# A change to a kernel

A Trainium2 kernel in raw Bass. Each change is traced through the code before it is run; then its result is given, and at the end why.

## The inputs

From the reference program:

~~~python
D_MODEL = 1024
BATCH = 1
SEQ = 512
DEPTH = 1
CHUNK = 64
LEFT_CHUNKS = 8
BAND = (LEFT_CHUNKS + 1) * CHUNK
N_HEADS = 8
HEAD_DIM = 64
D_ATTN = N_HEADS * HEAD_DIM
D_CONV = 512
CONV_K = 31
MAX_REL = 128
D_FF = 2816
FFN_CONV_K = 3
EPS = 1e-6
NEG_INF = -1e30
IN_WIDTHS = (D_ATTN, D_ATTN, D_ATTN, D_CONV, D_CONV, D_MODEL, D_MODEL)
D_IN = D_ATTN * 3 + D_CONV * 2 + D_MODEL * 2
DEPTH_2 = 2
N_MIXERS = 2
PLE_DIM = 256
NEG_BIG = -1e30
A_HEADS = 16
A_KV_HEADS = 4
A_GROUP = A_HEADS // A_KV_HEADS
A_HEAD_DIM = D_MODEL // A_HEADS
A_WIDTH = A_HEADS * A_HEAD_DIM
A_KV_WIDTH = A_KV_HEADS * A_HEAD_DIM
A_IN = A_WIDTH + 2 * A_KV_WIDTH + A_WIDTH
WINDOW = 128
BLOCK = 128
B_HEADS = 16
B_NOPE = 64
B_ROPE = 32
B_VDIM = 64
B_WIDTH = B_HEADS * B_VDIM
Q_LORA = 384
KV_LORA = 256
B_IN = Q_LORA + KV_LORA + B_ROPE + B_WIDTH
ROPE_THETA = 10000.0
Q_BLOCK = 128
N_A = (DEPTH_2 + 1) // 2
N_B = DEPTH_2 // 2
_drawn_inputs = setup_inputs
def setup_inputs(seed=0):
    out = dict(first_inputs(seed))
    for name, value in second_inputs(seed + 1).items():
        if name != "x":
            out[name + "_2"] = value
    return out
def setup_inputs(seed=0):
    import zlib
    import numpy as np
    out = dict(_drawn_inputs(seed))
    spreads = {}
    factors = {'b_ada': 3.992,
     'b_in': 8.0,
     'b_dw_conv': 8.0,
     'b_conv_ln': 8.0,
     'b_conv_o': 8.0,
     'b_dw_ffn': 8.0,
     'norm_g_2': 4.574,
     'a_sink_2': 64.0,
     'b_q_norm_2': 8.0,
     'b_kv_norm_2': 8.0,
     'ple_norm_g_2': 13.875}
    for name, (base, spread) in spreads.items():
        noise = np.random.default_rng([zlib.crc32(name.encode()), seed]).standard_normal(out[name].shape)
        drawn = base * np.exp(spread * noise) if base else spread * noise
        out[name] = __import__('jax').numpy.asarray(drawn.astype(out[name].dtype))
    for name, factor in factors.items():
        out[name] = (out[name] * factor).astype(out[name].dtype)
    return out
~~~

## The kernel

This version passes the check below. Parts that the changes do not touch are left out, as marked.

~~~python
from contextlib import ExitStack
import numpy as np
import concourse.bass as bass
from concourse import mybir
F32 = mybir.dt.float32
F32R = mybir.dt.float32r
ALU = mybir.AluOpType
ACT = mybir.ActivationFunctionType
AX = mybir.AxisListType
P = 128
TOK = 512
D = 1024
KT = D // P
NT = TOK // P
# ... lines 15 to 29 left out
B_HEADS, B_NOPE, B_ROPE, B_V = 16, 64, 32, 64
Q_LORA, KV_LORA = 384, 256
QT, KVT = Q_LORA // P, KV_LORA // P
PLE = 256
PT_K = PLE // P
# ... lines 35 to 39 left out
WEIGHT_LEAD = 3
LIN = 4
# ... lines 42 to 47 left out
CH = {}
N_CHUNKS = 0
for _name, _n in STAGES:
    CH[_name] = N_CHUNKS
# ... lines 52 to 64 left out
for _name, _count in (("pre_mix", KT), ("conv", CT), ("mix", KT), ("pre_ffn", KT), ("down", KT), ("norm_a", KT), ("a_out", KT),
                      ("a_gate", KT), ("lora", QT + KVT), ("b_out", KT), ("b_gate", KT)):
# ... lines 67 to 69 left out
def head_order():
    order = []
    for pair in range(A_KV // 2):
        for j in range(A_GROUP):
            order += [2 * pair * A_GROUP + j, (2 * pair + 1) * A_GROUP + j]
    return order
def mla_pieces(h, t):
    pieces = []
    if h % 2 == 0 and t >= 1:
        pieces.append(("q", h + 2, t - 1, t))
    if h % 2 == 1 and t <= 1:
        pieces.append(("k", h + 1, t, t + 1))
    if h % 2 == 1 and t >= 2:
        pieces.append(("q", h + 2, t - 2, t - 1))
    if h % 2 == 0 and t == 0:
        pieces.append(("q", h + 1, QT - 1, QT))
    pieces = [p for p in pieces if p[1] < 8 and not (h == 0 and t == 0)]
    if t >= 1 and 1 <= h <= 8:
        pieces.append(("o", h - 1, t - 1, t))
    if t == 0 and h >= 2:
# ... lines 90 to 96 stand in the diff
                order.append((kind, h))
    return order
def build(nc, t_x, t_w, t_ada, t_vecs, t_ident, t_rope, t_rope_k, t_rel, t_alibi, t_sink, t_p, out):
    with ExitStack() as ctx:
        base0 = [None]
        def sb(name, shape, dt=F32):
            return ctx.enter_context(nc.sbuf_tensor(name, shape, dt))
        def sem(name):
            return ctx.enter_context(nc.semaphore(name))
# ... lines 106 to 123 left out
        tmp = sb("tmp", [P, 2, TOK])
        col = sb("col", [P, 3, 4])
        rcol = sb("rcol", [P, NT])
# ... lines 127 to 163 left out
        va_hi, va_lo = at("va_hi", 40, [P, NT, 256], F32R), at("va_lo", 44, [P, NT, 256], F32R)
# ... lines 165 to 172 left out
        p_raw = at("p_raw", 88, [P, PT_K, TOK])
        p_hi, p_lo = at("p_hi", 92, [P, PT_K, TOK], F32R), at("p_lo", 96, [P, PT_K, TOK], F32R)
        gs2 = at("gs2", 72, [P, 2, TOK])
        vb_hi, vb_lo = at("vb_hi", 0, [P, NT, TOK], F32R), at("vb_lo", 8, [P, NT, TOK], F32R)
        z3 = at("z3", 32, [P, KT, TOK])
        cq_hi, cq_lo = at("cq_hi", 48, [P, QT, TOK], F32R), at("cq_lo", 54, [P, QT, TOK], F32R)
        ck_hi, ck_lo = at("ck_hi", 60, [P, KVT, TOK], F32R), at("ck_lo", 64, [P, KVT, TOK], F32R)
# ... lines 180 to 191 left out
        ps = ctx.enter_context(nc.psum_tensor("ps", [P, 8, TOK], F32))
        consts_in, x_in, rel_in, sink_in = sem("consts_in"), sem("x_in"), [sem(f"rel_in{i}") for i in range(2)], sem("sink_in")
        alibi_in, p_in, out_done = [sem(f"alibi_in{i}") for i in range(2)], sem("p_in"), sem("out_done")
# ... lines 195 to 205 left out
        tmp_w, hi_done = sem("tmp_w"), sem("hi_done")
        lin_done = sem("lin_done")
# ... lines 208 to 216 left out
        R = h_ready
# ... lines 218 to 220 left out
        evicted = []
        def plan(n, s, start=0, per=1):
            first = len(evicted)
            evicted.extend((s, start + per * (j + 1)) for j in range(n))
            return first
        LT = {}
# ... lines 227 to 231 left out
        LT["qk"] = plan(8, R["qk"])
        LT["v"] = plan(NT, R["v"])
        LT["gates"] = plan(2 * KT, R["gate_sig"])
        LT["o1"] = len(evicted)
        for i in range(H1 // 2):
            evicted += [(R["o1_half"], i + 1), (R["o1"], i + 1)]
        LT["ac"] = plan(2 * KT, R["gate_a"])
        LT["mix"] = plan(KT, R["y_f"])
        up_free = 2
        LT["up"] = len(evicted)
        for i in range(FT):
            evicted += [(R["u_val"], up_free + i + 1), (R["u_gate"], up_free + i + 1)]
        n_up = len(evicted)
        LT["a_q"] = plan(KT, R["q_a"])
        LT["a_k"] = plan(2, R["k_a"])
        LT["a_z"] = plan(KT, R["z_t"])
        LT["a_v"] = plan(NT, R["v_a"])
        LT["o2"] = len(evicted)
        for i in range(A_HEADS // 2):
            evicted += [(R["o2_half"], i + 1), (o_full, i + 1)]
        for l, s in (("a", 0), ("b", KT)):
            if l == "b":
                LT["b_c"] = len(evicted)
# ... lines 255 to 266 stand in the diff
            LT[l + "_gate"] = plan(KT, R["gt"], s)
        class Attn:
            def __init__(self, heads, n0, rows, q, k, vv, pbuf, pt, spans, lin, over_keys):
                self.heads, self.n0, self.rows, self.q, self.k, self.v = heads, n0, rows, q, k, vv
                self.p, self.pt, self.spans, self.lin, self.over_keys = pbuf, pt, spans, lin, over_keys
                self.p_at = 1 if pbuf is p2 else 0
        def half(h):
# ... lines 274 to 279 left out
        attn1 = Attn(H1, 0, half, lambda h: (qk_hi[half(h), h // 2, :], qk_lo[half(h), h // 2, :]),
                     lambda h: (qk_hi[half(h), 4 + h // 2, :], qk_lo[half(h), 4 + h // 2, :]),
                     lambda h, s: (v_hi[:, s, P * (h // 2):P * (h // 2) + P], v_lo[:, s, P * (h // 2):P * (h // 2) + P]),
                     p1, (pt1_hi, pt1_lo), causal, lambda h: LT["o1"] + h, [[(0, 0, 2), (1, 1, 2)], [(0, 2, 4), (1, 2, 4), (2, 2, 4), (3, 3, 4)]])
        attn2 = Attn(A_HEADS, n1, half, lambda h: (b_hi[half(h), h // 2, :], b_lo[half(h), h // 2, :]),
                     lambda h: (ka_hi[half(h), h // 8, :], ka_lo[half(h), h // 8, :]),
                     lambda h, s: (va_hi[:, s, P * (h // 8):P * (h // 8) + P], va_lo[:, s, P * (h // 8):P * (h // 8) + P]),
                     p2, (pt2_hi, pt2_lo), band, lambda h: LT["o2"] + h, [[(0, 0, 2), (1, 0, 2), (2, 1, 2)], [(2, 2, 4), (3, 2, 4), (1, 2, 3)]])
        def mla(hf):
            order = mla_tiles()
# ... lines 290 to 300 left out
        def chunks_of(name, tiles, per=1, first=None):
# ... lines 302 to 316 left out
        for hf in range(2):
# ... lines 318 to 339 left out
        def _(pool):
# ... lines 341 to 394 left out
            for u in range(16):
                if u == 0:
                    pool.wait_ge(lin_done, LT["o1"] + H1)
# ... lines 398 to 410 left out
            def pair_lo(pair, hi, lo, i, first, ready):
                pool.wait_ge(o_hi, first + i + 1)
                pool.tensor_tensor(lo[:, i, :], pair[:, i % 2, :], hi[:, i, :].bitcast(F32), ALU.subtract).then_inc(ready, 1)
                pool.wait_ge(ready, i + 1)
            for layer in range(2):
# ... lines 416 to 426 left out
                else:
                    for g in range(16):
                        pool.wait_ge(R["q_t"], g + 1)
# ... lines 430 to 444 left out
                pool.dma_start(p_raw[:, :, :], t_p[layer]).then_inc(p_in, 16)
# ... lines 446 to 449 left out
        def _(pe):
# ... lines 451 to 465 left out
            def tiles(name, n, src, ready=None, base=0, kt=KT, per=1, between=None):
                for f in range(n):
                    o = free_bank(LT[name] + f)
                    w = weights(CH[name] + f // per)
                    for k in range(kt):
                        if ready is not None:
                            pe.wait_ge(ready, base + k + 1)
                        m = mm3(o, cols(w, P * (f % per * kt + k)), (src[0][:, k, :], src[1][:, k, :]), k == 0, k == kt - 1)
                    m.then_inc(lin_done, 1)
                    if between is not None:
                        between(f)
            def token_tiles(tile, chunk, n_chunks, src, width, kt, base_step, skip=False):
                banks = [free_bank(tile + t) for t in range(NT)]
                per = kt // n_chunks
                for j in range(n_chunks):
                    w = weights(chunk + j)
                    for kk in range(per):
                        k = j * per + kk
                        for t in range(NT):
                            m = mm3(banks[t][:, 0:width], (src[0][:, k, P * t:P * t + P], src[1][:, k, P * t:P * t + P]),
                                    cols(w, kk * width, width), k == 0, k == kt - 1)
                            if k == kt - 1:
                                m.then_inc(lin_done, 1)
                            elif kk == per - 1 and t == NT - 1:
                                m.then_inc(v_step, 1)
# ... lines 491 to 494 left out
            def square_sum(k, n):
                if k == 0:
                    begin_event()
                q = squares[0]
                pe.wait_ge(sq_ready, q + 1)
                pe.matmul(ps[:, STAT_BANK, :], ones[:, :], sq[:, q % 2, :], start=(k == 0), stop=(k == n - 1)).then_inc(sq_used, 1)
                squares[0] += 1
            def added_squares(name):
                q = squares[0]
                assert q == SQ[name]
                begin_event()
                pe.wait_ge(sq_used, q + KT - 2)
                pe.matmul(ps[:, STAT_BANK, :], ones[:, :], sq[:, 0, :], start=True, stop=False).then_inc(sq_used, 1)
                pe.wait_ge(sq_ready, q + KT)
                pe.matmul(ps[:, STAT_BANK, :], ones[:, :], sq[:, 1, :], start=False, stop=True).then_inc(sq_used, 1)
                squares[0] += KT
# ... lines 511 to 518 left out
            def scores(a, h, t):
# ... lines 520 to 526 left out
                mm3(ps[:, S_BANK + n % 2, 0:P * (e - b)], cols(q, P * t), cols(k, P * b, P * (e - b)), True, True).then_inc(s_done, 1)
# ... lines 528 to 541 left out
            def values(a, h, part, keys_half=None):
# ... lines 543 to 552 left out
                if keys_half != 0:
                    m.then_inc((v_half, lin_done)[part], 1)
# ... lines 555 to 571 left out
            A, B = (a_hi, a_lo), (b_hi, b_lo)
            pe.wait_ge(ones_set, 1)
            for k in range(KT):
                square_sum(k, KT)
            mod_group(0, acc_a[:, 0, :])
            mod_group(1, acc_a[:, 1, :])
            tiles("glu", 8, A, R["h1"])
            tiles("qk", 8, A)
            token_tiles(LT["v"], CH["v"], 4, A, D_ATTN, KT, 0)
            def conv_norm(f):
                if f == 9:
                    pe.wait_ge(conv_step, CONV_K * (CT - 1))
                    pe.wait_ge(conv_step_p, CONV_K - 1)
                    pe.wait_ge(stat_free, events[0])
# ... lines 586 to 592 stand in the diff
            tiles("gates", 2 * KT, A, between=conv_norm)
            mod_group(2, acc_g)
            pe.wait_ge(mod_ready, 3)
            pe.wait_ge(R["qk"], 8)
# ... lines 597 to 601 left out
            for f in range(KT):
                w = weights(CH["ac"] + f)
                for j, src in enumerate(((qk_hi, qk_lo), (cv_hi, cv_lo))):
# ... lines 605 to 609 left out
                    m.then_inc(lin_done, 1)
            mod_group(4, acc_b)
            tiles("mix", KT, (y_hi, y_lo), R["y"])
            mod_group(5, acc_b)
            added_squares("mix")
            for k in range(KT):
                square_sum(k, KT)
            with pe.Fori(0, FT // 2) as i:
                for j in range(4):
# ... lines 619 to 626 left out
                    m.then_inc(lin_done, 1)
# ... lines 628 to 647 left out
            for k in range(KT):
                if k == 0:
                    pe.wait_ge(R["y_d"], 1)
                square_sum(k, KT)
            pe.wait_ge(R["y_d"], KT)
            for k in range(KT):
                square_sum(k, KT)
            tiles("a_q", KT, A, R["in_a"])
            tiles("a_k", 2, A)
            tiles("a_z", KT, A)
            pe.wait_ge(rs_ready, 6)
            begin_event()
            for t in range(NT):
                m = pe.transpose(ps[:, STAT_BANK, P * t:P * t + P], rs[:, 5 % 3, P * t:P * t + P], ident[:, :])
            m.then_inc(R["rcol_t"], 1)
            token_tiles(LT["a_v"], CH["a_v"], 2, A, 256, KT, 3)
            pe.wait_ge(R["q_a"], KT)
            pe.wait_ge(R["k_a"], 2)
            pe.wait_ge(R["v_a"], NT)
            attention(attn2)
            def rest(l, src, after, o_ready):
                pe.wait_ge(pt_ready, n2 if l == "a" else n2 + 16 * NT)
                pe.wait_ge(o_ready, 8)
                tiles(l + "_out", KT, src)
                added_squares(l + "_out")
# ... lines 673 to 691 stand in the diff
                    if begin == 0:
                        free_bank(tile)
                    for k in range(begin, end):
                        m = mm3(o, cols(w, P * (at + k)), (src[0][:, k, :], src[1][:, k, :]), k == 0, k == n - 1, skip=True)
                    if end == n:
                        m.then_inc(lin_done, 1)
                def queries(h, begin=0, end=QT):
                    project(a.q_lin(h), h, h % 2 * QT, (cq_hi, cq_lo), begin, end, QT)
                def keys(h, begin=0, end=KVT):
                    project(a.k_lin(h), h, 2 * QT, (ck_hi, ck_lo), begin, end, KVT)
                def before(h):
                    pe.wait_ge(R["q_b"], 8 * hf + h + 1)
                    pe.wait_ge(R["k_b"], 8 * hf + h + 1)
                    if h == 0:
                        pe.wait_ge(R["v_b"], NT * (hf + 1))
                def after(h, t):
                    for kind, head, begin, end in mla_pieces(h, t):
                        if kind == "o":
                            values(a, head, begin // 2, begin % 2)
                        else:
# ... lines 712 to 720 stand in the diff
            def split(n):
                if n >= N_CHUNKS:
                    return
                act.wait_ge(w_land[n % RAW], 16 * (n // RAW + 1))
                if n >= SLOTS:
                    act.wait_ge(*used_at[n - SLOTS])
                act.activation(w_hi[:, n % SLOTS, :], w_raw[:, n % RAW, :], ACT.Copy).then_inc(w_hi_done, 1)
            def hi_of_tmp(dst, n=None):
                act.wait_ge(tmp_w, tmps[0] + 1)
                act.activation(dst, tmp[:, tmps[0] % 2, :] if n is None else tmp[:, tmps[0] % 2, 0:n], ACT.Copy).then_inc(hi_done, 1)
                tmps[0] += 1
            def square(src, s, val, added=None):
# ... lines 733 to 736 left out
                slot = q % 2 if added is None else min(added, 1)
                act.activation(sq[:, slot, :], src, ACT.Square).then_inc(sq_ready, 1)
                sqs[0] += 1
            def rsqrt(n):
                act.wait_ge(sq_used, sqs[0])
                act.activation(rs[:, rss[0] % 3, :], ps[:, STAT_BANK, :], ACT.Ln, bias=EPS, scale=1.0 / n).then_inc(stat_free, 1)
# ... lines 743 to 762 left out
            def norms(a, n):
# ... lines 764 to 768 left out
                act.activation(p, p, ACT.Copy, scale=col[:, 2, n % 4:n % 4 + 1]).then_inc(p_ready_act, 1)
            def turn_hi(a, h, t):
# ... lines 771 to 775 left out
                if t == 2 and h:
                    act.wait_ge(lin_done, a.lin(h - 1) + 1)
                act.activation(a.pt[0][:, b:e, P * t:P * t + P],
                               ps[:, T_BANK + n % 2, P * b:P * e].rearrange("p (s q) -> p s q", q=P), ACT.Copy).then_inc(pt_hi_done, 1)
# ... lines 780 to 796 left out
            def pairs_of(pair, hi, first, base):
                def hi_part(i):
                    act.wait_ge(o_full, first + base + i + 1)
                    act.activation(hi[:, base + i, :], pair[:, (base + i) % 2, :], ACT.Copy).then_inc(o_hi, 1)
# ... lines 801 to 809 left out
            for k in range(KT):
                act.wait_ge(tmp_w, tmps[0] + 1)
                act.activation(a_hi[:, k, :], tmp[:, tmps[0] % 2, :], ACT.Identity, bias=mod[:, k:k + 1]).then_inc(hi_done, 1)
                tmps[0] += 1
            for f in range(CT):
                for j in range(2):
                    split(CH["glu"] + 2 * f + j + WEIGHT_LEAD)
                act.wait_ge(lin_done, LT["glu"] + 2 * f + 2)
# ... lines 818 to 821 left out
            def conv_products(n):
                for k in range(prods[0], min(prods[0] + n, CONV_K)):
# ... lines 824 to 827 left out
                    else:
                        if k > 2:
                            act.wait_ge(conv_step_p, k - 2)
                        act.activation(sq[:, k % 2, :], src, ACT.Copy, scale=w).then_inc(conv_prod, 1)
# ... lines 832 to 839 left out
            for t in range(NT):
                act.wait_ge(lin_done, LT["v"] + t + 1)
                act.activation(v_hi[:, t, :], ps[:, (LT["v"] + t) % LIN, :], ACT.Copy).then_inc(hi_done, 1)
            for j in range(2 * KT):
                split(CH["gates"] + j + WEIGHT_LEAD)
                act.wait_ge(lin_done, LT["gates"] + j + 1)
# ... lines 846 to 866 left out
            for k in range(KT):
                act.activation(gate_b[:, k, :], gate_t[:, k, :], ACT.Copy).then_inc(R["gate_sig"], 1)
# ... lines 869 to 879 left out
            for k in range(CT):
                act.activation(cv_hi[:, k, :], c_acc[:, k, :], ACT.Copy).then_inc(hi_done, 1)
# ... lines 882 to 892 left out
            for k in range(KT):
                act.wait_ge(tmp_w, tmps[0] + 1)
                act.activation(a_hi[:, k, :], tmp[:, tmps[0] % 2, :], ACT.Identity,
                               bias=mod[:, 3 * KT + k:3 * KT + k + 1]).then_inc(hi_done, 1)
# ... lines 897 to 901 left out
            with act.Fori(0, FT // 2) as i:
                for pair in range(2):
                    for j in range(2):
# ... lines 905 to 907 left out
                        act.wait_ge(lin_done, i * 4 + (LT["up"] + k))
                        act.activation(w_hi[:, n % SLOTS, :], w_raw[:, n % RAW, :], ACT.Copy).then_inc(w_hi_done, 1)
                    act.wait_ge(tmp_w, i * 2 + (t0 + pair))
                    for j, (c, s, b_at, w_at) in enumerate(((c_val, R["u_val"], 0, 0), (c_gate[:, :], R["u_gate"], FT, FT))):
                        bank = (LT["up"] + 2 * pair + j) % LIN
                        act.wait_ge(lin_done, i * 4 + (LT["up"] + 2 * pair + j + 1))
# ... lines 914 to 916 left out
                        act.activation(u_ff[:, 2 * pair + j, U0:U0 + TOK], ps[:, bank, :], ACT.Copy).then_inc(s, 1)
                    act.wait_ge(R["cf_gate"], i * 4 + (2 * pair + 2))
                    act.activation(gel, c_gate[:, :], ACT.Gelu_apprx_tanh).then_inc(R["gel"], 1)
                    act.wait_ge(tmp_w, i * 2 + (t0 + pair + 1))
                    act.activation(g_hi.rearrange("p k n -> p (k n)")[:, bass.ds(i * (2 * TOK) + pair * TOK, TOK)],
                                   tmp[:, (t0 + pair) % 2, :], ACT.Copy).then_inc(hi_done, 1)
# ... lines 923 to 925 left out
            with act.Fori(0, (FT - 6) // 4) as i:
                for j in range(4):
# ... lines 928 to 930 left out
                    act.activation(w_hi[:, n % SLOTS, :], w_raw[:, n % RAW, :], ACT.Copy).then_inc(w_hi_done, 1)
# ... lines 932 to 936 left out
            def scaled_input(hi, gain, k, s, val, added=None):
                square(x[:, k, :], s, val, added)
                act.activation(hi[:, k, :], x[:, k, :], ACT.Identity, scale=v(gain, k)).then_inc(hi_done, 1)
# ... lines 940 to 954 left out
            for f in range(2):
                split(CH["a_v"] + f + WEIGHT_LEAD)
            evs[0] += 1
            for t in range(NT):
                hi_of_tmp(va_hi[:, t, :], 256)
            act.wait_ge(sink_in, 16)
            attention(attn2, pairs_of(o_pair2, b_hi, 0, 0))
            def rest(l, after, nxt):
                i = 0 if l == "a" else 1
# ... lines 964 to 973 stand in the diff
                    split(CH[l + "_gate"] + k + WEIGHT_LEAD)
                    act.wait_ge(R["gt"], KT * i + k + 1)
                    act.activation(gs2[:, k % 2, :], gs2[:, k % 2, :], ACT.Sigmoid).then_inc(R["gsig"], 1)
                    if nxt is not None:
                        scaled_input(nxt, "norm_b", k, R["x_ple"], KT * i + k + 1, k)
                    else:
# ... lines 980 to 992 stand in the diff
            for k in range(QT + KVT):
                hi_of_tmp(cq_hi[:, k, :] if k < QT else ck_hi[:, k - QT, :])
            for f in range(KT):
                split(CH["b_z"] + f + WEIGHT_LEAD)
                act.wait_ge(R["z_tb"], f + 1)
                if f:
                    act.wait_ge(R["z_b"], f)
                act.activation(zs3[:, :], z3[:, f, :], ACT.Sigmoid).then_inc(R["z_sigb"], 1)
# ... lines 1001 to 1009 stand in the diff
                    if h >= 2:
                        act.wait_ge(s_done, a.n0 + NT * (h - 1))
                    if h % 2:
                        act.wait_ge(R["k_b"], 8 * hf + h)
                    act.activation(k3_hi[0:64, h % 2, :], src, ACT.Copy).then_inc(hi_done, 1)
                def query_hi(h):
                    act.wait_ge(R["q_r"], 8 * hf + h + 1)
                    if h >= 2:
                        act.wait_ge(s_done, a.n0 + NT * (h - 1))
                    act.activation(q3_hi[0:96, h % 2, :], q3_f[0:96, :], ACT.Copy).then_inc(hi_done, 1)
                    if h % 2:
                        split(CH[f"b_h{hf}"] + h // 2 + WEIGHT_LEAD)
# ... lines 1022 to 1025 left out
                    if t == 2 - h % 2 and 1 <= h <= 6:
                        query_hi(h + 1)
                    if t == 2 and h % 2 == 1 and h + 1 < 8:
                        key_hi(h + 1)
# ... lines 1030 to 1035 stand in the diff
        @block.vector
        def _(dve):
            tmps, his, lin, steps, taps, units, rss, evs = [0], [0], [0], [0], [0], [0], [0], [0]
            def split(n):
                if n >= N_CHUNKS:
                    return
                dve.wait_ge(w_hi_done, n + 1)
                dve.tensor_tensor(w_lo[:, n % SLOTS, :], w_raw[:, n % RAW, :], w_hi[:, n % SLOTS, :].bitcast(F32),
                                  ALU.subtract).then_inc(w_lo_done, 1)
# ... lines 1045 to 1048 left out
            def lo(dst, src, hi, ready):
                his[0] += 1
                dve.wait_ge(hi_done, his[0])
                return dve.tensor_tensor(dst, src, hi.bitcast(F32), ALU.subtract).then_inc(ready, 1)
            def tmp_slot():
                tmps[0] += 1
                return tmp[:, (tmps[0] - 1) % 2, :]
            def lo_of_tmp(dst, hi, ready, n=TOK):
                lo(dst, tmp[:, (tmps[0] - 1) % 2, 0:n], hi, ready)
            def bank(tile):
                dve.wait_ge(lin_done, tile + 1)
                return ps[:, tile % LIN, :]
# ... lines 1061 to 1064 left out
            def mod_unit():
# ... lines 1066 to 1068 left out
                slot, turn = (u % 6, u // 6) if late < 0 else (6 + late % len(ada_b), late // len(ada_b))
                src = ada_a[:, u % 6, :] if late < 0 else ada_b[late % len(ada_b)][:, :]
                acc = acc_a[:, u // 8, :] if u < 16 else acc_b[:, :]
                dve.wait_ge(ada_land[slot], 16 * (turn + 1))
                k = u % 8
                if k == 0:
                    if u >= 24:
                        dve.wait_ge(mod_sum, u // 8 + 2)
                    dve.tensor_scalar(acc, src, c_act[:, 0:1], None, ALU.mult).then_inc(ada_used, 1)
                else:
                    dve.wait_ge(ada_used, u)
                    dve.scalar_tensor_tensor(acc, src, c_act[:, k:k + 1], acc, ALU.mult, ALU.add).then_inc(ada_used, 1)
# ... lines 1081 to 1085 left out
            def gain(i, name, grp, add):
                dve.scalar_tensor_tensor(gvec[:, KT * i:KT * i + KT], mod[:, KT * grp:KT * grp + KT], add, v(name, 0, KT),
                                         ALU.add, ALU.mult).then_inc(gains, 1)
            def conv_taps(n):
                for _ in range(n):
                    i = taps[0]
                    if i == CONV_K * (CT - 1):
                        return
                    taps[0] += 1
                    k, f = divmod(i, CT - 1)
                    src, w = u_pad[:, f, k:k + TOK], v("w_dw", k * CT + f)
                    if k == 0:
                        dve.tensor_scalar(c_acc[:, f, :], src, w, v("b_dw", f), ALU.mult, ALU.add).then_inc(conv_step, 1)
                    else:
                        dve.wait_ge(conv_step, i - CT + 2)
                        dve.scalar_tensor_tensor(c_acc[:, f, :], src, w, c_acc[:, f, :], ALU.mult, ALU.add).then_inc(conv_step, 1)
# ... lines 1102 to 1133 left out
            def norms(a, n):
# ... lines 1135 to 1139 left out
                dve.tensor_scalar(p, p, col[:, 2, n % 4:n % 4 + 1], None, ALU.mult).then_inc(p_ready, 1)
# ... lines 1141 to 1168 left out
            def outs_of(a, op, hi, lo_, half_sem, ready, base=0):
                def half_out(h):
# ... lines 1171 to 1174 left out
                    else:
                        m.then_inc(tmp_w, 1)
# ... lines 1177 to 1194 left out
            def modulated(r, i, grp, ready):
                for k in range(KT + 1):
                    if 2 <= k < KT:
                        dve.wait_ge(ready, k - 1)
                    if k < KT:
                        dve.scalar_tensor_tensor(tmp_slot(), x[:, k, :], gvec[:, KT * i + k:KT * i + k + 1], r, ALU.mult,
                                                 ALU.mult).then_inc(tmp_w, 1)
                    if k:
                        his[0] += 1
                        dve.wait_ge(hi_done, his[0])
                        dve.scalar_tensor_tensor(a_lo[:, k - 1, :], tmp[:, (tmps[0] - (2 if k < KT else 1)) % 2, :],
# ... lines 1206 to 1210 left out
            for f in range(CT):
                for j in range(2):
                    split(CH["glu"] + 2 * f + j + WEIGHT_LEAD)
                src = bank(LT["glu"] + 2 * f)
                dve.wait_ge(R["glu_sig"], f + 1)
                dve.scalar_tensor_tensor(u_pad[:, f, PAD:PAD + TOK], src, v("b_in", BI_GA + f), sig[:, :], ALU.add,
                                         ALU.mult).then_inc(R["glu"], 1)
            dve.wait_ge(R["glu"], CT)
            for f in range(8):
                split(CH["qk"] + f + WEIGHT_LEAD)
                src = bank(LT["qk"] + f)
# ... lines 1222 to 1228 stand in the diff
                conv_taps(5)
            for t in range(NT):
                lo(v_lo[:, t, :], bank(LT["v"] + t), v_hi[:, t, :], R["v"])
            def out1(h, rows, dst, src):
                return dve.tensor_scalar(dst, src, vecs[rows, VO["b_in"] + BI_V + h // 2:VO["b_in"] + BI_V + h // 2 + 1], None, ALU.add)
# ... lines 1234 to 1240 stand in the diff
                        dve.scalar_tensor_tensor(c_acc[:, k, :], ps[:, STAT_BANK, :], -1.0 / D_CONV, c_acc[:, k, :], ALU.mult,
                                                 ALU.add).then_inc(R["ln_mean"], 1)
                if j == 13:
                    r = wait_rs()
                    for k in range(CT):
                        dve.tensor_tensor(c_acc[:, k, :], c_acc[:, k, :], r, ALU.mult).then_inc(R["cn"], 1)
                    for k in range(CT):
                        dve.wait_ge(R["cn_sig"], k + 1)
                        dve.tensor_scalar(c_acc[:, k, :], c_acc[:, k, :], v("g_ln", k), v("b_ln", k), ALU.mult, ALU.add).then_inc(R["cn"], 1)
                        dve.wait_ge(R["cn"], CT + k + 1)
                        dve.tensor_tensor(c_acc[:, k, :], c_acc[:, k, :], sq[:, k % 2, :], ALU.mult).then_inc(R["cs"], 1)
            mod_group(2)
            attention(attn1, outs_of(attn1, out1, qk_hi, qk_lo, R["o1_half"], R["o1"]))
            for k in range(CT):
                lo(cv_lo[:, k, :], c_acc[:, k, :], cv_hi[:, k, :], R["cv"])
            mod_group(3)
            for f in range(KT):
                split(CH["ac"] + f + WEIGHT_LEAD)
                t0 = LT["ac"] + 2 * f
                dve.tensor_tensor(gprod[:, 0, :], bank(t0), x[:, f, :], ALU.mult).then_inc(R["gate_a"], 1)
                dve.scalar_tensor_tensor(gprod[:, 1, :], bank(t0 + 1), v("b_conv_o", f), gate_b[:, f, :], ALU.add,
                                         ALU.mult).then_inc(R["gate_a"], 1)
                for _ in range((2, *[1] * (KT - 2), 0)[f]):
                    mod_unit()
                slot = tmp_slot()
                dve.wait_ge(R["gate_a"], 2 * f + 2)
                dve.tensor_tensor(slot, gprod[:, 0, :], gprod[:, 1, :], ALU.add).then_inc(tmp_w, 1)
                lo_of_tmp(y_lo[:, f, :], y_hi[:, f, :], R["y"])
            mod_group(4)
            for k in range(KT):
# ... lines 1271 to 1273 left out
                dve.tensor_copy(y_f[:, k, :], bank(LT["mix"] + k)).then_inc(R["y_f"], 1)
# ... lines 1275 to 1279 left out
            def residual(y, order, i, ready):
# ... lines 1281 to 1283 left out
                for k in range(KT + 1):
                    if k < KT:
                        dve.scalar_tensor_tensor(y[:, k, :], y[:, k, :], gvec[:, KT * i + k:KT * i + k + 1], r, ALU.mult,
                                                 ALU.mult).then_inc(dve_step, 1)
# ... lines 1288 to 1297 left out
            with dve.Fori(0, FT // 2) as i:
                for pair in range(2):
# ... lines 1300 to 1304 left out
                    for tap in (1, 0):
                        for j, (c, s, u_s, w_at) in enumerate(((c_val, R["cf_val"], R["u_val"], 0), (c_gate[:, :], R["cf_gate"], R["u_gate"], FT))):
# ... lines 1307 to 1310 left out
                            dve.scalar_tensor_tensor(c, u_ff[:, 2 * pair + j, tap:tap + TOK],
                                                     vecs[:, bass.ds(i * 2 + (VO["w_dwf"] + tap * 2 * FT + w_at + pair), 1)],
                                                     c, ALU.mult, ALU.add).then_inc(s, 1)
                    dve.wait_ge(R["gel"], i * 2 + (pair + 1))
                    dve.wait_ge(R["cf_val"], i * 4 + (2 * pair + 2))
                    slot = (t0 + pair) % 2
                    dve.tensor_tensor(tmp[:, slot, :], gel, c_val, ALU.mult).then_inc(tmp_w, 1)
                    dve.wait_ge(hi_done, i * 2 + (h0 + pair + 1))
# ... lines 1319 to 1334 left out
            for k in range(KT):
                dve.tensor_copy(y_d[:, KT - 1 - k, :], ps[:, KT - 1 - k, :]).then_inc(R["y_d"], 1)
            dve.wait_ge(R["y_d"], KT)
            def scaled_lo(lo_, hi, gain_, k, s, val, ready):
                his[0] += 1
                dve.wait_ge(s, val)
                dve.wait_ge(hi_done, his[0])
# ... lines 1342 to 1347 left out
            for f in range(KT):
                split(CH["a_q"] + f + WEIGHT_LEAD)
                src = bank(LT["a_q"] + f)
                slot = tmp_slot()
                dve.scalar_tensor_tensor(slot, src, HD ** -0.5, r, ALU.mult, ALU.mult).then_inc(tmp_w, 1)
                lo_of_tmp(b_lo[:, f, :], b_hi[:, f, :], R["q_a"])
            for f in range(2):
                split(CH["a_k"] + f + WEIGHT_LEAD)
                src = bank(LT["a_k"] + f)
                slot = tmp_slot()
                dve.tensor_tensor(slot, src, r, ALU.mult).then_inc(tmp_w, 1)
                lo_of_tmp(ka_lo[:, f, :], ka_hi[:, f, :], R["k_a"])
            def silu_tiles(name, z, sg, t_sem, sig_sem, ready):
                for f in range(KT):
                    split(CH[name] + f + WEIGHT_LEAD)
                    dve.tensor_tensor(z[:, f, :], bank(LT[name] + f), r, ALU.mult).then_inc(t_sem, 1)
                    dve.wait_ge(t_sem, f + 1)
                    dve.wait_ge(sig_sem, f + 1)
                    dve.tensor_tensor(z[:, f, :], z[:, f, :], sg[:, :], ALU.mult).then_inc(ready, 1)
            silu_tiles("a_z", z2, zs, R["z_t"], R["z_sig"], R["z_a"])
            for f in range(2):
                split(CH["a_v"] + f + WEIGHT_LEAD)
# ... lines 1370 to 1380 stand in the diff
            def gated(a, z, pair, half_sem, ready, base=0):
                def half_out(h):
                    rows, i = half(h), base + h // 2
                    if i >= 2 and h % 2 == 0:
                        dve.wait_ge(ready, i - 1)
                    dve.tensor_tensor(pair[rows, i % 2, :], bank(a.lin(h))[rows, :], z[rows, i, :], ALU.mult
# ... lines 1387 to 1389 left out
            def rest(l, after, nxt):
                i = 0 if l == "a" else 1
                if l == "b":
                    dve.wait_ge(w_lo_done, CH["b_out"] + WEIGHT_LEAD)
                for k in range(KT):
# ... lines 1395 to 1405 stand in the diff
                    split(CH[l + "_gate"] + k + WEIGHT_LEAD)
                    g = gs2[:, k % 2, :]
                    dve.tensor_tensor(g, bank(LT[l + "_gate"] + k), r, ALU.mult).then_inc(R["gt"], 1)
                    dve.wait_ge(R["gsig"], KT * i + k + 1)
                    dve.wait_ge(R["pl"], KT * i + k + 1)
                    step(dve.tensor_tensor(pl[:, k, :], pl[:, k, :], g, ALU.mult))
                    dve.tensor_tensor(x[:, k, :], x[:, k, :], pl[:, k, :], ALU.add).then_inc(R["x_ple"], 1)
                    if nxt is not None:
                        scaled_lo(nxt[1], nxt[0], "norm_b", k, R["x_ple"], KT * i + k + 1, R["in_b"])
            rest("a", (a_hi, a_lo), (b_hi, b_lo))
            r = wait_rs()
            for f in range(QT + KVT):
                split(CH["b_c"] + f + WEIGHT_LEAD)
                dve.tensor_tensor(cq_f[:, f, :], bank(LT["b_c"] + f), r, ALU.mult).then_inc(R["cq"], 1)
            split(CH["b_c"] + 5 + WEIGHT_LEAD)
            src = bank(LT["b_c"] + 5)
            dve.tensor_tensor(kr_f[64:128, :], src[64:128, :], r[64:128, :], ALU.mult).then_inc(R["kr"], 1)
            dve.wait_ge(R["kr"], 1)
            dve.wait_ge(R["rope_k"], 16)
            dve.tensor_tensor(kr_r[64:96, :], kr_f[96:128, :], rope_k[96:128, :], ALU.mult)
            step(dve.tensor_tensor(kr_f[64:96, :], kr_f[64:96, :], rope_k[64:96, :], ALU.mult))
            dve.tensor_tensor(kr_f[64:96, :], kr_f[64:96, :], kr_r[64:96, :], ALU.add).then_inc(R["kr_sum"], 1)
            dve.wait_ge(R["kr_sum"], 1)
            for b in range(2):
                lo(k3_lo[64:96, b, :], kr_f[64:96, :], k3_hi[64:96, b, :], R["kr"])
            dve.wait_ge(R["cq"], QT + KVT)
            for part, (n0_, n_, name, hi, lo_) in enumerate(((0, QT, "q_norm", cq_hi, cq_lo), (QT, KVT, "kv_norm", ck_hi, ck_lo))):
                r2 = wait_rs()
                for k in range(n_):
                    slot = tmp_slot()
                    dve.scalar_tensor_tensor(slot, cq_f[:, n0_ + k, :], v(name, k), r2, ALU.mult, ALU.mult).then_inc(tmp_w, 1)
                    lo_of_tmp(lo_[:, k, :], hi[:, k, :], R["cqn"])
            silu_tiles("b_z", z3, zs3, R["z_tb"], R["z_sigb"], R["z_b"])
            for hf in range(2):
# ... lines 1440 to 1447 stand in the diff
                def query(h):
                    src = bank(a.q_lin(h))
                    if hf or h:
                        dve.wait_ge(R["q_b"], 8 * hf + h)
                    dve.tensor_tensor(q3_f[0:96, :], src[0:96, :], rope[0:96, :], ALU.mult)
                    dve.tensor_tensor(q3_r[64:96, :], src[96:128, :], rope[96:128, :], ALU.mult).then_inc(R["q_t"], 1)
                def query_lo(h):
                    lo(q3_lo[0:96, h % 2, :], q3_f[0:96, :], q3_hi[0:96, h % 2, :], R["q_b"])
                def first(h, t):
                    if t == 0 and h % 2 == 0 and 2 <= h <= 6:
                        key_lo(h + 1)
                    if t == 3 - h % 2 and 1 <= h <= 6:
                        query_lo(h + 1)
                    if t == 3 and h % 2 == 1 and h + 1 < 8:
                        key_lo(h + 1)
                def after(h, t):
                    if t == 1 - h % 2 and 1 <= h <= 6:
# ... lines 1465 to 1473 stand in the diff
            for k in range(KT):
                dve.scalar_tensor_tensor(x[:, k, :], x[:, k, :], v("final_g", k), r, ALU.mult, ALU.mult).then_inc(R["fin"], 1)
def _feature_tiles(a):
    t = np.ascontiguousarray(a.T)
# ... lines 1478 to 1480 left out
def _weight_stream(i):
# ... lines 1482 to 1512 left out
    order = head_order()
# ... lines 1514 to 1530 left out
    for half in range(2):
# ... lines 1532 to 1539 left out
def _constants():
    half = B_ROPE // 2
# ... lines 1542 to 1550 left out
def kernel(**inputs):
# ... lines 1552 to 1576 left out
    args = [nc.dram_tensor(n, a.shape, mybir.dt.from_np(a.dtype), kind="ExternalInput").ap() for n, a in arrays.items()]
    args.append(nc.dram_tensor("out_0", (P, KT, TOK), F32, kind="ExternalOutput").ap())
# ... lines 1579 to 1582 left out
~~~

## The check

Each version is built for the chip and then run in the instruction-level simulator with its race detector on. The run must end, and the outputs must be finite and agree with the reference within bounds. A version can fail by a data race, a semaphore race, a deadlock, NaN or inf, wrong values, a read of memory that it has not written, or a refusal by the build. The simulator fills memory that was never written with NaN and refuses most reads of bytes that still belong to an earlier tile. The race detector takes semaphore waits and drains, with what follows from them, as order. Queue order serves between TensorE's matmuls and transposes, except in the row-tile case below; on another engine it does not order a compute instruction's write after an earlier compute instruction's read, whatever the distance. It also counts as data races, when nothing orders them, two engines on one PSUM bank and 32-partition quadrant, reads included; two matmuls from different row tiles of one tiling mode into one bank and quadrant; and two Pool instructions in which different Q7 cores both read or both write the same 16 partitions, the cores being counted from each operand's start partition. A wait on an engine's compute instruction covers its earlier compute instructions. Most reads of SBUF or PSUM bytes last written under another tensor's name are refused, padding included.

## Change 1, to the kernel above

~~~diff
--- before.py
+++ after.py
@@ -90,7 +90,7 @@
         pieces.append(("o", h - 2, 3, 4))
     return pieces
 def mla_tiles():
-    order = [("k", 0), ("q", 0), ("q", 1)]
+    order = [("k", 0), ("q", 0)] + [("v", t) for t in range(NT)] + [("q", 1)]
     for i in range(NT * 8 + NT + 1):
         for kind, h, _, end in mla_pieces(*divmod(i, NT)):
             if end == {"k": KVT, "q": QT, "o": 4}[kind]:
@@ -255,12 +255,13 @@
                 evicted += [(R["cq"], j + 1) for j in range(QT + KVT)] + [(R["kr"], 1)]
                 LT["b_z"] = plan(KT, R["z_tb"])
                 for half in range(2):
-                    LT[f"b_v{half}"] = plan(NT, R["v_b"], NT * half)
                     for kind, h in mla_tiles():
                         g = 8 * half + h
                         if h == 0 and kind == "k":
                             LT[f"b_h{half}"] = len(evicted)
-                        evicted.append({"k": (R["k_b"], g + 2), "q": (R["q_t"], g + 1),
+                        if h == 0 and kind == "v":
+                            LT[f"b_v{half}"] = len(evicted)
+                        evicted.append({"v": (R["v_b"], NT * half + h + 1), "k": (R["k_b"], g + 2), "q": (R["q_t"], g + 1),
                                         "o": (R["o3_half"], g // 2 + 1) if h % 2 == 0 else (o_full, A_HEADS // 2 + g // 2 + 1)}[kind])
             LT[l + "_out"] = plan(KT, R["x_attn"], s)
             LT[l + "_ple"] = plan(KT, R["pl"], s)
@@ -586,7 +587,7 @@
                     for k in range(CT):
                         m = pe.matmul(ps[:, STAT_BANK, :], ones[:, :], c_acc[:, k, :], start=(k == 0), stop=(k == CT - 1))
                     m.then_inc(R["ln_sum"], 1)
-                if f == 11:
+                if f == 12:
                     pe.wait_ge(R["ln_mean"], CT)
                     for k in range(CT):
                         square_sum(k, CT)
@@ -673,19 +674,18 @@
                 base = 0 if l == "a" else PT_K
                 tiles(l + "_ple", KT, (p_hi, p_lo), R["p"], base, kt=PT_K, per=4)
                 tiles(l + "_gate", KT, after, R["in_g"], 0 if l == "a" else KT)
-                added_squares(l + "_gate")
             rest("a", B, A, R["o2"])
-            tiles("b_c", 6, B, R["in_b"])
-            for k in range(QT):
-                square_sum(k, QT)
-            for k in range(KVT):
-                square_sum(k, KVT)
-            tiles("b_z", KT, B)
+            tiles("b_c", 6, B, R["in_b"], between=lambda f: added_squares("a_gate") if f == 0 else None)
+            def lora_norms(f):
+                if f < 2:
+                    n = (QT, KVT)[f]
+                    for k in range(n):
+                        square_sum(k, n)
+            tiles("b_z", KT, B, between=lora_norms)
             pe.wait_ge(R["cqn"], QT + KVT)
             pe.wait_ge(R["kr"], 3)
             for hf in range(2):
                 a = attn3[hf]
-                token_tiles(LT[f"b_v{hf}"], CH[f"b_v{hf}"], 1, (ck_hi, ck_lo), TOK, KVT, 0)
                 def project(tile, h, at, src, begin, end, n):
                     w = weights(CH[f"b_h{hf}"] + h // 2)
                     o = ps[:, tile % LIN, :]
@@ -712,9 +712,11 @@
                             (queries if kind == "q" else keys)(head, begin, end)
                 keys(0)
                 queries(0)
+                token_tiles(LT[f"b_v{hf}"], CH[f"b_v{hf}"], 1, (ck_hi, ck_lo), TOK, KVT, 0)
                 queries(1)
                 attention(a, before, after)
             rest("b", A, B, R["o3"])
+            added_squares("b_gate")
         @block.scalar
         def _(act):
             tmps, sqs, rss, evs, prods = [0], [0], [0], [0], [0]
@@ -964,10 +966,11 @@
                 for k in range(KT):
                     split(CH[l + "_out"] + k + WEIGHT_LEAD)
                     scaled_input(after, f"ple_g{i}", k, R["x_attn"], KT * i + k + 1, k)
+                    if k == KT // 2:
+                        act.wait_ge(p_in, 16 * (i + 1))
+                        for kk in range(PT_K):
+                            act.activation(p_hi[:, kk, :], p_raw[:, kk, :], ACT.Copy).then_inc(hi_done, 1)
                 rsqrt(D)
-                act.wait_ge(p_in, 16 * (i + 1))
-                for k in range(PT_K):
-                    act.activation(p_hi[:, k, :], p_raw[:, k, :], ACT.Copy).then_inc(hi_done, 1)
                 for k in range(2):
                     split(CH[l + "_ple"] + k + WEIGHT_LEAD)
                 for k in range(KT):
@@ -980,13 +983,13 @@
                         square(x[:, k, :], R["x_ple"], KT * i + k + 1, k)
                 rsqrt(D)
             rest("a", a_hi, b_hi)
+            for f in range(QT + KVT + 1):
+                split(CH["b_c"] + f + WEIGHT_LEAD)
             for f in range(QT + KVT):
-                split(CH["b_c"] + f + WEIGHT_LEAD)
                 square(cq_f[:, f, :], R["cq"], f + 1)
                 if f == QT - 1:
                     rsqrt(Q_LORA)
             rsqrt(KV_LORA)
-            split(CH["b_c"] + 5 + WEIGHT_LEAD)
             act.wait_ge(R["kr_sum"], 1)
             for b in range(2):
                 act.activation(k3_hi[64:96, b, :], kr_f[64:96, :], ACT.Copy).then_inc(hi_done, 1)
@@ -1001,9 +1004,6 @@
             for hf in range(2):
                 a = attn3[hf]
                 split(CH[f"b_v{hf}"] + WEIGHT_LEAD)
-                for t in range(NT):
-                    act.wait_ge(lin_done, LT[f"b_v{hf}"] + t + 1)
-                    act.activation(vb_hi[:, t, :], ps[:, (LT[f"b_v{hf}"] + t) % LIN, :], ACT.Copy).then_inc(hi_done, 1)
                 def key_hi(h):
                     src = ps[64 * (h % 2):64 * (h % 2) + 64, a.k_lin(h - h % 2) % LIN, :]
                     act.wait_ge(lin_done, a.k_lin(h - h % 2) + 1)
@@ -1030,6 +1030,9 @@
                 key_hi(0)
                 key_hi(1)
                 query_hi(0)
+                for t in range(NT):
+                    act.wait_ge(lin_done, LT[f"b_v{hf}"] + t + 1)
+                    act.activation(vb_hi[:, t, :], ps[:, (LT[f"b_v{hf}"] + t) % LIN, :], ACT.Copy).then_inc(hi_done, 1)
                 query_hi(1)
                 attention(a, pairs_of(o_pair3, a_hi, A_HEADS // 2, 4 * hf), after, first)
             rest("b", b_hi, None)
@@ -1222,7 +1225,7 @@
                 slot = tmp_slot()
                 scale = HD ** -0.5 if f < 4 else 1.0
                 dve.tensor_scalar(slot, src, v("b_in", f), scale, ALU.add, ALU.mult).then_inc(tmp_w, 1)
-                conv_taps(3)
+                conv_taps(3 if f < 6 else 1)
                 lo_of_tmp(qk_lo[:, f, :], qk_hi[:, f, :], R["qk"])
             for j in range(4):
                 split(CH["v"] + j + WEIGHT_LEAD)
@@ -1234,7 +1237,7 @@
             for j in range(2 * KT):
                 split(CH["gates"] + j + WEIGHT_LEAD)
                 if j < 10:
-                    conv_taps(5)
+                    conv_taps(6 if j < 5 else 5)
                 if j == 10:
                     dve.wait_ge(R["ln_sum"], 1)
                     for k in range(CT):
@@ -1370,11 +1373,15 @@
             dve.wait_ge(R["rcol_t"], 1)
             dve.tensor_copy(rcol[:, :], ps[:, STAT_BANK, :].rearrange("p (t q) -> p t q", q=P)[:, :, 0]).then_inc(stat_free, 1)
             dve.wait_ge(stat_free, 7)
-            for t in range(NT):
-                src = bank(LT["a_v"] + t)
-                slot = tmp_slot()
-                dve.tensor_scalar(slot[:, 0:256], src[:, 0:256], rcol[:, t:t + 1], None, ALU.mult).then_inc(tmp_w, 1)
-                lo_of_tmp(va_lo[:, t, :], va_hi[:, t, :], R["v_a"], 256)
+            for t in range(NT + 1):
+                if t >= 2 and t < NT:
+                    dve.wait_ge(R["v_a"], t - 1)
+                if t < NT:
+                    src = bank(LT["a_v"] + t)
+                    dve.tensor_scalar(tmp_slot()[:, 0:256], src[:, 0:256], rcol[:, t:t + 1], None, ALU.mult).then_inc(tmp_w, 1)
+                if t:
+                    slot = (tmps[0] - (2 if t < NT else 1)) % 2
+                    lo(va_lo[:, t - 1, :], tmp[:, slot, 0:256], va_hi[:, t - 1, :], R["v_a"])
             dve.wait_ge(sink_in, 16)
             dve.tensor_scalar(sink[:, 1, :], sink[:, 0, :], -1.0, None, ALU.mult).then_inc(R["z_a"], 1)
             dve.wait_ge(R["z_a"], KT + 1)
@@ -1395,11 +1402,12 @@
                     split(CH[l + "_out"] + k + WEIGHT_LEAD)
                     dve.tensor_tensor(x[:, k, :], bank(LT[l + "_out"] + k), x[:, k, :], ALU.add).then_inc(R["x_attn"], 1)
                     scaled_lo(after[1], after[0], f"ple_g{i}", k, R["x_attn"], KT * i + k + 1, R["in_g"])
-                for k in range(PT_K):
-                    lo(p_lo[:, k, :], p_raw[:, k, :], p_hi[:, k, :], R["p"])
-                for k in range(2):
-                    split(CH[l + "_ple"] + k + WEIGHT_LEAD)
+                    if k == KT // 2:
+                        for kk in range(PT_K):
+                            lo(p_lo[:, kk, :], p_raw[:, kk, :], p_hi[:, kk, :], R["p"])
                 for k in range(KT):
+                    if k % 4 == 0:
+                        split(CH[l + "_ple"] + k // 4 + WEIGHT_LEAD)
                     dve.tensor_copy(pl[:, k, :], bank(LT[l + "_ple"] + k)).then_inc(R["pl"], 1)
                 r = wait_rs()
                 for k in range(KT):
@@ -1440,8 +1448,6 @@
                 a = attn3[hf]
                 dve.wait_ge(w_lo_done, CH[f"b_v{hf}"] + WEIGHT_LEAD)
                 split(CH[f"b_v{hf}"] + WEIGHT_LEAD)
-                for t in range(NT):
-                    lo(vb_lo[:, t, :], bank(LT[f"b_v{hf}"] + t), vb_hi[:, t, :], R["v_b"])
                 def key_lo(h):
                     src = bank(a.k_lin(h - h % 2))[64 * (h % 2):64 * (h % 2) + 64, :]
                     lo(k3_lo[0:64, h % 2, :], src, k3_hi[0:64, h % 2, :], R["k_b"])
@@ -1465,9 +1471,12 @@
                         query(h + 1)
                 key_lo(0)
                 key_lo(1)
-                for h in range(2):
-                    query(h)
-                    query_lo(h)
+                query(0)
+                query_lo(0)
+                for t in range(NT):
+                    lo(vb_lo[:, t, :], bank(LT[f"b_v{hf}"] + t), vb_hi[:, t, :], R["v_b"])
+                query(1)
+                query_lo(1)
                 attention(a, gated(a, z3, o_pair3, R["o3_half"], R["o3"], 4 * hf), after, first)
             rest("b", (b_hi, b_lo), None)
             r = wait_rs()
~~~

### Trace

1. Hunks in order.
 - `mla_tiles`: tiles `("v", t)` go between q0 and q1.
 - `evicted`: `LT["b_v.."]` is now found inside that order; semaphore `v_b`.
 - PE: the LN squares move from gates tile 11 to 12.
 - PE: `added_squares("a_gate")` moves behind b_c tile 0; the lora squares move behind b_z tiles 0 and 1; the b_v tiles move behind `queries(0)`.
 - PE: `added_squares("b_gate")` stays behind `rest`.
 - ACT: `p_hi` moves to k == 4 of the out loop; the six b_c splits are hoisted; the `vb_hi` copies move behind `query_hi(0)`.
 - DVE: the tap counts change; `va_lo` is pipelined over `tmp`; `p_lo` moves to k == 4; the ple splits are spread out; `vb_lo` moves behind `query_lo(0)`.

2. Tile numbering. With T = `LT["b_h0"]`, the order is k0=T, q0=T+1, v0..v3=T+2..T+5, q1=T+6. Before it was v=T..T+3, k0=T+4, q0=T+5, q1=T+6, so every tile from q1 on keeps its number and bank. The `h == 0 and kind == "v"` test fires once per half. The evictions are `v_b` ≥ 4·half+t+1. The body of `mla(hf)` that looks up tiles is left out; the printed callers use `a.k_lin` and `a.q_lin`.

3. Can `token_tiles` hang on its four banks? `free_bank` for T+2 and T+3 wants evictions T-2 and T-1 (in half 0, z_tb 7 and 8). T+4 wants k0's eviction, `k_b` ≥ 2, and T+5 wants q0's, `q_t` ≥ 1. DVE issues `key_lo(0)`, `key_lo(1)`, `query(0)` before any v read. ACT issues `key_hi(0)`, `key_hi(1)`, `query_hi(0)` first, needing only tiles T and T+1, the `k_b` of DVE's `key_lo(0)` and the Pool's `q_r`. Nothing there needs v. q1 wants T+2's eviction, `v_b` ≥ 1, which DVE gives before `query(1)`. In half 1 the numbers become k_b 10, q_t 9, v_b 5, with the same order. No cycle.

4. Is each bank safe? ACT reads v bank t after `lin_done`, DVE after `hi_done`, and PE returns after `v_b`. k0's bank is rewritten only after `k_b` 2, past both halves' reads. q0's two DVE reads lie at or before the `q_t` increment.

5. Does `hi_done` pair up? ACT: key0, key1, query0, v0..v3, query1. DVE: the same eight. The pairing is exact.

6. In half 1, `key_hi(0)` has no `s_done` wait, and the v copies that used to precede it are gone. Could it overwrite `k3_hi` under half 0's scores? It waits `lin_done` ≥ k0+1, and k0 is issued after `attention` of half 0. The Trainium skill's TensorE page states that matmuls start and complete in program order. `vb_hi` has the same cover through the v tiles, and `query(0)` waits `q_b` ≥ 8.

7. Weight ring. PE now takes chunk b_h+0 before b_v. By the end of the b_z loop, splits have reached b_z+7+3 = b_v+2, so both are present. The later `split(CH[b_h]+3)` sits in `query_hi(1)`, behind the v copies, so a wait for b_v's use can be met. The line that sets `used_at` for b_v is left out, but its tile numbers come through LT.

8. LN squares after tile 12. Tile 12 needs gate tile 8 evicted and chunk 12, split at j=9. DVE waits `ln_sum` at j=10 (raised after tile 9) and `wait_rs` at j=13. `ln_mean` needs nothing from tile 12. The exact ACT trip is left out; a square pass at j ≥ 9 already has chunk 12 split and tile 8 drained.

9. Taps: the need is 31·3 = 93. New: 6·3+2·1 = 20, plus v 20, plus 5·6+5·5 = 55, total 95 with the return at 93. After j=8 the count is 90, and j=9 does the last three. PE's wait for 93 is met; the old total was 94.

10. `added_squares("a_gate")` after b_c tile 0. ACT's `rsqrt(D)` waits for these squares. Does tile 0 wait for ACT beyond it? It needs `in_b` 8, chunk b_c+0 (split at gate k=5) and gate tile 4 evicted, all before `rsqrt`. The `squares[0]` assertion sees the same sequence. The pool adds are unchanged, and `begin_event` keeps its order.

11. Hoisted splits. Taking a four-slot ring (SLOTS is unprinted), f=5 splits b_c+8 and wants b_c tile 4 done. Tile 4 needs `cq` 1, which DVE gives after `split(b_c+3)`, using ACT's f=0. Tile 4's chunk comes from DVE's f=1. The ACT squares are not needed, so this advances. Then b_z tile 0 needs cq 3 and b_z tile 1 needs cq 4; chunks b_c+6 and b_c+7 are split by DVE f=3 and f=4. PE then sums three squares, ACT runs `rsqrt(Q_LORA)`, PE issues tile 1 and sums two. `stat_free` alternates as before. b_z tile 3 needs `kr` 1 and tile 4 needs `z_tb` 1, both obtainable.

12. `p_hi` at k == 4. `hi_done` order on ACT is inputs 0..4, p0, p1, inputs 5..7; DVE has the same. `p_in` comes from a DMA that Pool issues before the printed tail of its layer; the adding code is left out, but that DMA's wait was already needed. Could p_hi (offset 92) and p_lo (96) hit attention data still read? ACT has waited `x_attn` ≥ 5, which DVE raised after out tile 4, and PE runs that after all `values`. Out tiles 5..7 still read only `src` and weights. In layer 1 the old `p` readers, the a_ple tiles, are long done. `R["p"]` still reaches 2 and 4.

13. Ple splits on DVE. The out loop ends with chunk out+10 = ple+2, so PE has both ple chunks. ACT's `split(ple+4)` wants ple tile 3 at the latest; tiles 0..3 need only out evictions. DVE copies 0..3, splits ple+4, copies 4..7. Tile 7 needs `pl` 4, already given.

14. `va_lo`. Let tmps=0 (parity only). t=0 writes slot 0; t=1 writes slot 1 and reads (2-2)%2=0; t=2 waits `v_a` 1, writes slot 0, reads 1; t=3 waits `v_a` 2, writes slot 1, reads 0; t=4 reads (4-1)%2=1. DVE queue order does not protect the write after the read, but each `v_a` wait covers that read, and the `lo` behind it had waited for ACT's `hi_done`. The first two writes follow the self-waits in `silu_tiles`, which cover the a_k reads. The final `z_a` wait covers the last reads of `tmp` before any later reuse.

15. The riskiest new access is PE writing v2 and v3 into the banks of k0 and q0, closed by the eviction entries `k_b` g+2 and `q_t` g+1. Hidden bookkeeping (`chunks_of`, `mla`) leaves some doubt, but the printed lines yield no failing order. The forecast is a pass.

Verdict before the run: it passes the check (chance of passing: 84 in 100).

### Result

The version passed the check.

## Why change 1 passed

A near version deadlocked:

~~~text
DeadlockException: Deadlock detected!
simulate(): machine quiescent with 19 timeline(s) still parked — deadlock:
  core 0 I-10595: parked on SemWait { wait: SyncWait { sync_type: semaphore, id: 217, ant_name: Some("ready_ln_sum"), wait_mode: sem_ge_imm, wait_value: Some(1), wait_reg: None }, receive_overhead_ns: 7 }
  core 0 I-13153: parked on SemWait { wait: SyncWait { sync_type: semaphore, id: 112, ant_name: Some("w_lo_done"), wait_mode: sem_ge_reg, wait_value: None, wait_reg: Some("SP_tmp_142") }, receive_overhead_ns: 0 }
[cut]
~~~

From that version to this one:

~~~diff
--- before.py
+++ after.py
@@ -984,11 +984,11 @@
                 rsqrt(D)
             rest("a", a_hi, b_hi)
+            for f in range(QT + KVT + 1):
+                split(CH["b_c"] + f + WEIGHT_LEAD)
             for f in range(QT + KVT):
-                split(CH["b_c"] + f + WEIGHT_LEAD)
                 square(cq_f[:, f, :], R["cq"], f + 1)
                 if f == QT - 1:
                     rsqrt(Q_LORA)
             rsqrt(KV_LORA)
-            split(CH["b_c"] + 5 + WEIGHT_LEAD)
             act.wait_ge(R["kr_sum"], 1)
             for b in range(2):
@@ -1238,5 +1238,5 @@
                 split(CH["gates"] + j + WEIGHT_LEAD)
                 if j < 10:
-                    conv_taps(5)
+                    conv_taps(6 if j < 5 else 5)
                 if j == 10:
                     dve.wait_ge(R["ln_sum"], 1)
~~~

The easiest place to break is the tap count. PE, behind gates tile 9, runs `pe.wait_ge(conv_step, CONV_K * (CT - 1))`, which is 31·3 = 93, before it raises `ln_sum`; DVE blocks on `ln_sum` at j = 10 and supplies no taps after j = 9.

The change cuts the qk loop to 6·3 + 2·1 = 20. The v loop gives 20, and `conv_taps(6 if j < 5 else 5)` gives 55. The sum is 95, and `conv_taps` returns at 93. The near version kept `conv_taps(5)`: 20 + 20 + 50 = 90. PE stays at 93 and DVE waits for `ln_sum` ≥ 1, the wait named in the message. The parked `w_lo_done` wait on an `SP_tmp` register is likely a consequence, since DVE's splits stop there. The old kernel had 24 + 20 + 50 = 94. The deciding rule comes from the code.

The near version also interleaved the b_c splits with the squares. If `square` waits on the reuse of a `sq` slot (left out), ACT would likely stop at f = 2, before its f = 3 split of chunk b_c+6, while PE needs that chunk for b_z tile 0 before it consumes those squares. The hoisted loop removes that cycle. The earlier stop hides it: not run separately.

On a chip. No chip run of this version is shown, and a pass in the simulator leaves that open.

The trace in hindsight. The forecast was right. Step 9 decided it: 20 + 20 + 55 = 95, 90 after j = 8, and the last three at j = 9, exactly the place where the near version fell short. Step 11 closed the second difference by noting that the splits do not need the squares. Steps 7, 11 and 13 rest on an unprinted `SLOTS`, steps 2 and 7 on the unprinted bodies of `mla` and `chunks_of`, step 8 on the left-out ACT gate trip, and step 12 on the Pool code before the `p_raw` DMA. The pass settles these doubts for the simulator only.

To carry over. When work units are moved between loops ahead of a fixed-count wait, re-add the units issued before the producer blocks and compare them with that count. When squares are consumed later on PE, check that the weight splits PE needs first do not sit behind those squares on ACT.
